# A change to a kernel

A Trainium2 kernel in Tile. Each change is traced through the code before it is run; then its result is given, and at the end why.

## The inputs

From the reference program:

~~~python
D_MODEL = 2048
BATCH = 1
SEQ = 1024
DEPTH = 1
D_MIX = D_MODEL
POOL_WIDTH = D_MIX // 2
N_POOL_GROUPS = 4
POOL_GROUP_WIDTH = POOL_WIDTH // N_POOL_GROUPS
POOL_WINDOWS = (2, 4, 8, 16)
ATTN_WIDTH = D_MIX - POOL_WIDTH
HEAD_DIM = 128
N_HEADS = ATTN_WIDTH // HEAD_DIM
N_KV_HEADS = 2
HEAD_GROUP = N_HEADS // N_KV_HEADS
IDX_HEADS = 16
IDX_DIM = 64
TOPK_MAX = 256
ATTN_BLOCK = 128
N_BUCKETS = 32
MAX_DISTANCE = 128
N_GROUPS = 4
EXPERTS_PER_GROUP = 8
N_EXPERTS = N_GROUPS * EXPERTS_PER_GROUP
TOPK_EXPERTS = 2
D_EXPERT = D_MODEL // 4
MOE_BLOCK = 128
EPS = 1e-6
NEG_INF = -1e30
P_IN = (POOL_WIDTH + N_HEADS * HEAD_DIM + 2 * N_KV_HEADS * HEAD_DIM
        + IDX_HEADS * IDX_DIM + IDX_DIM + IDX_HEADS)
kernel_name = "hybrid_pool_dsa_hmoe_block"
_drawn_inputs = setup_inputs
def setup_inputs(seed: int = 0) -> dict:
    key = jax.random.key(seed)
    ks = jax.random.split(key, 20)
    f32 = jnp.float32
    nrm = lambda k, shape, sc: jax.random.normal(k, shape, f32) * sc
    return {
        "x": nrm(ks[0], (BATCH, SEQ, D_MODEL), 1.0),
        "c": nrm(ks[1], (BATCH, D_MODEL), 1.0),
        "w_ada": nrm(ks[2], (DEPTH, D_MODEL, 6 * D_MODEL), 0.5 * D_MODEL ** -0.5),
        "b_ada": nrm(ks[3], (DEPTH, 6 * D_MODEL), 0.02),
        "g_mix": 1.0 + nrm(ks[4], (DEPTH, D_MODEL), 0.05),
        "w_in": nrm(ks[5], (DEPTH, D_MODEL, P_IN), D_MODEL ** -0.5),
        "w_pool": nrm(ks[6], (DEPTH, N_POOL_GROUPS, POOL_GROUP_WIDTH, POOL_GROUP_WIDTH), POOL_GROUP_WIDTH ** -0.5),
        "pool_scale": 1.0 + nrm(ks[7], (DEPTH, POOL_WIDTH), 0.1),
        "rel_bias": nrm(ks[8], (N_BUCKETS, N_HEADS), 0.5),
        "w_out": nrm(ks[9], (DEPTH, D_MIX, D_MODEL), D_MIX ** -0.5),
        "g_ffn": 1.0 + nrm(ks[10], (DEPTH, D_MODEL), 0.05),
        "w_group": nrm(ks[11], (DEPTH, D_MODEL, N_GROUPS), D_MODEL ** -0.5),
        "b_group": nrm(ks[12], (DEPTH, N_GROUPS), 0.01),
        "w_router": nrm(ks[13], (DEPTH, D_MODEL, N_EXPERTS), D_MODEL ** -0.5),
        "b_router": nrm(ks[14], (DEPTH, N_EXPERTS), 0.01),
        "w_gate": nrm(ks[15], (DEPTH, N_EXPERTS, D_MODEL, D_EXPERT), D_MODEL ** -0.5),
        "w_up": nrm(ks[16], (DEPTH, N_EXPERTS, D_MODEL, D_EXPERT), D_MODEL ** -0.5),
        "w_down": nrm(ks[17], (DEPTH, N_EXPERTS, D_EXPERT, D_MODEL), D_EXPERT ** -0.5),
        "g_final": 1.0 + nrm(ks[18], (D_MODEL,), 0.05),
    }
def setup_inputs(seed=0):
    import zlib
    import numpy as np
    out = dict(_drawn_inputs(seed))
    spreads = {}
    factors = {'g_mix': 3.957, 'rel_bias': 4.409, 'g_ffn': 3.101, 'b_group': 8.0, 'b_router': 8.0}
    for name, (base, spread) in spreads.items():
        noise = np.random.default_rng([zlib.crc32(name.encode()), seed]).standard_normal(out[name].shape)
        drawn = base * np.exp(spread * noise) if base else spread * noise
        out[name] = __import__('jax').numpy.asarray(drawn.astype(out[name].dtype))
    for name, factor in factors.items():
        out[name] = (out[name] * factor).astype(out[name].dtype)
    return out
~~~

## The kernel

This version passes the check below. Parts that the changes do not touch are left out, as marked.

~~~python
import math
from collections import deque
from contextlib import ExitStack
import concourse.bass as bass
import concourse.tile as tile
from concourse import mybir
from concourse._compat import with_exitstack
F32 = mybir.dt.float32
F32R = mybir.dt.float32r
BF16 = mybir.dt.bfloat16
I32 = mybir.dt.int32
AF = mybir.ActivationFunctionType
OP = mybir.AluOpType
AX = mybir.AxisListType
PSUM = bass.MemoryType.PSUM
DRAM = bass.MemoryType.DRAM
P = 128
D = 2048
KT = D // P
S = 1024
HT = 512
NB = S // P
# ... lines 23 to 27 left out
CAP, CAP2, NBIG = 112, 64, 16
NE = 32
# ... lines 30 to 36 left out
def t5_steps():
    out, nxt = [], 1
    for rel in range(16, 129):
        b = int(math.log(rel / 16) / math.log(8) * 16 + 1e-9)
        while nxt <= b and nxt <= 15:
# ... lines 42 to 44 left out
class Later:
# ... lines 46 to 50 left out
    def pump(self, amount):
        self.credit += amount
        while self.q and self.credit > 0:
            c, fn = self.q.popleft()
# ... lines 55 to 58 left out
    def drain(self):
        while self.q:
            self.q.popleft()[1]()
@with_exitstack
def hybrid_block(ctx, tc, x, c, w_ada, b_ada, g_mix, w_in, w_pool, pool_scale, rel_bias, w_out,
# ... lines 64 to 71 left out
    def scratch(name, shape, dt=F32):
        return dram.tile(shape, dt, name=name)
    qT_d = [scratch(f"qT_d{i}", [1024, S]) for i in range(2)]
    yT_d = scratch("yT_d", [1024, S])
    oT_d = scratch("oT_d", [1024, S])
    kT_d = [scratch(f"kT_d{i}", [256, S]) for i in range(2)]
    v_d = [scratch(f"v_d{i}", [S, 256]) for i in range(2)]
# ... lines 79 to 85 stand in the diff
    last = tc.keep_in_program_order
    def mm_ps():
        return psum.tile([P, 512], F32, name="mm", bufs=4)
    def tr_ps():
        return psum.tile([P, 512], F32, name="tr", bufs=4)
    def split(hi, lo, src, pin=None):
        for i in (nc.scalar.copy(hi, src), nc.vector.tensor_sub(lo, src, hi.bitcast(F32))):
            if pin:
                pin(i)
    def mm3(o, a, b, first, final, pin=None):
        i = nc.tensor.matmul(o, a[0], b[0], start=first, stop=False)
        if pin:
            pin(i)
        nc.tensor.matmul(o, a[0], b[1], start=False, stop=False)
        nc.tensor.matmul(o, a[1], b[0], start=False, stop=final)
    ident = cst.tile([P, P], F32, name="ident")
    before = cst.tile([P, P], BF16, name="before")
# ... lines 103 to 106 left out
    pid = cst.tile([P, 1], F32, name="pid")
    nc.gpsimd.iota(pid, pattern=[[0, 1]], base=0, channel_multiplier=1,
                   allow_small_or_imprecise_dtypes=True)
    def rstd(r, ss):
        n = r.shape[-1]
        nc.vector.tensor_scalar(r, ss, 1.0 / D, EPS, op0=OP.mult, op1=OP.add)
# ... lines 113 to 117 left out
        nc.vector.tensor_scalar(z, z, -0.5, 1.5, op0=OP.mult, op1=OP.add)
# ... lines 119 to 131 left out
    with ExitStack() as es:
# ... lines 133 to 135 left out
        for hf in (1, 0):
# ... lines 137 to 142 left out
        wst = es.enter_context(tc.tile_pool(name="wst", bufs=2))
        ev = es.enter_context(tc.tile_pool(name="ev", bufs=4))
        sm = es.enter_context(tc.tile_pool(name="sm", bufs=3))
        jp = wst.tile([P, P], I32, name="jp", tag="wraw")
        nc.gpsimd.iota(jp, pattern=[[1, P]], base=0, channel_multiplier=-1)
        nc.vector.tensor_scalar(ident, jp, 0.0, None, op0=OP.is_equal)
        nc.vector.tensor_scalar(before, jp, 0.0, None, op0=OP.is_gt)
        def evt():
            return ev.tile([P, 528], F32, name="ev")
        def load_w(col0, k0, nk, w):
            wt = max(w, P)
            raw = wst.tile([P, nk, wt], F32, name="wraw")
# ... lines 155 to 175 left out
        def tick(rate, at, of, fill, cols=1):
# ... lines 177 to 180 left out
        def col(col0, rate, fill=(), bank=mm_ps, by_half=False, ps=None, width=P, pin=None, t0=0):
            ps = ps or [bank(), bank()]
            fill = list(fill)
# ... lines 184 to 198 left out
        def key(g, fill=()):
# ... lines 200 to 212 left out
        def pool_mix(pl, g, wp, ps, bank):
            w = WIN[g]
            wph, wpl = wp
            us, zs = {}, [None, None]
# ... lines 217 to 223 left out
            def mix(hf, i):
# ... lines 225 to 247 left out
                if hf == 0:
                    cn = sm.tile([P, 16], F32, name="cn")
                    nc.gpsimd.iota(cn, pattern=[[1, 16]], base=1, channel_multiplier=0,
                                   allow_small_or_imprecise_dtypes=True)
# ... lines 252 to 257 left out
        def pair(g, bank, rate=0, fill=(), before=None):
            fill = list(fill)
# ... lines 260 to 277 left out
        def pool_fill(g, wp, ps, pl, bank, at=(1, 8, 11, 14, 22, 26)):
# ... lines 279 to 293 left out
        for t in range(NB):
# ... lines 295 to 306 left out
            for k2 in range(KT // 2):
                pt = tr_ps()
# ... lines 309 to 326 left out
        for hf in range(2):
# ... lines 328 to 338 left out
        def scaled(k_):
# ... lines 340 to 342 left out
            pa = tr_ps()
# ... lines 344 to 424 left out
        ps = pair(3, mm_ps, before=ahead)
# ... lines 426 to 428 left out
        ps = pair(2, tr_ps, fill=f)
# ... lines 430 to 432 left out
        ps = col(C_KI, RATE, f, width=80)
# ... lines 434 to 547 left out
        with e1:
            ix = e1.enter_context(tc.tile_pool(name="ix", bufs=1, reuse_waits="tile"))
# ... lines 550 to 575 left out
            def score(m, ps):
                held = {}
                def stack(a, hf):
                    r0 = a * 64
# ... lines 580 to 607 left out
            for m in range(8):
                fill = score(m, nxt)
# ... lines 610 to 615 left out
            for b in range(NB):
                dg = sc[b][:, b * P:(b + 1) * P]
                nc.gpsimd.affine_select(dg, dg, pattern=[[-1, P]], compare_op=OP.is_ge, fill=NEG,
                                        base=0, channel_multiplier=1)
            topk(range(2, NB), (6, 7))
        with ExitStack() as e1:
# ... lines 622 to 634 left out
            def bucket():
# ... lines 636 to 640 left out
                nc.gpsimd.iota(rl, pattern=[[-1, 384]], base=255, channel_multiplier=0,
                               allow_small_or_imprecise_dtypes=True)
# ... lines 643 to 654 left out
            def value(hf):
# ... lines 656 to 663 left out
                for t in range(0, 4, 2):
# ... lines 665 to 668 left out
                    r0 = hf * HT + t * P
# ... lines 670 to 696 left out
    def pool_of(es, name):
        return es.enter_context(tc.tile_pool(name=name, bufs=1, reuse_waits="tile"))
    wp0 = [pool_of(wo1, f"wo0_{i}") for i in range(4)]
    wp1 = wo1.enter_context(tc.tile_pool(name="wo1", bufs=1, reuse_waits="tile"))
    def out_chunk(k0, n4, pool):
        raw = wp1.tile([P, 2, 512], F32, name="oraw", bufs=2)
# ... lines 703 to 715 left out
    with ExitStack() as es:
        kv = es.enter_context(tc.tile_pool(name="kv", bufs=1, reuse_waits="tile"))
        lg = es.enter_context(tc.tile_pool(name="lg", bufs=1, reuse_waits="tile"))
# ... lines 719 to 737 left out
        def probs(b, g):
# ... lines 739 to 742 left out
            for hh in range(4):
# ... lines 744 to 748 left out
                st = lg.tile([P, 3], F32, name="st", bufs=4)
# ... lines 750 to 771 left out
        def weigh(b, g, pr):
            po = tr_ps()
            for s_ in range(b + 1):
                pt = tr_ps()
                for hh in range(4):
                    nc.tensor.transpose(pt[:, hh * P:(hh + 1) * P], pr[hh][:, s_ * P:(s_ + 1) * P], ident)
                ph = lg.tile([P, 512], F32R, name="pTh", bufs=2)
                pl_ = lg.tile([P, 512], F32R, name="pTl", bufs=2)
                split(ph, pl_, pt)
                gs = slice(g * P, (g + 1) * P)
                mm3(po, tuple(t[:, s_ % 4, gs] for t in vv[s_ // 4]), (ph, pl_), s_ == 0, s_ == b)
            oe = lg.tile([P, 512], F32, name="oe", bufs=2)
            nc.scalar.copy(oe, po)
# ... lines 785 to 787 left out
        def row_load(i):
            r, ns = i // 4, slice(i % 4 * 512, (i % 4 + 1) * 512)
            a = at.tile([P, 512], F32, name="ra", bufs=2)
            nc.sync.dma_start(a, acc_d[r * P:(r + 1) * P, ns])
            accs[i] = a
        def row_sum(i):
            r, n0 = i // 4, i % 4 * 512
            ro = at.tile([P, 512], F32, name="ro")
            nc.sync.dma_start(ro[0:1, :], b_ada[(r + 2) * D + n0:(r + 2) * D + n0 + 512].rearrange("(o n) -> o n", o=1))
            pa = tr_ps()
            last(nc.tensor.matmul(pa[:32, :], ones, accs.pop(i), start=True, stop=True))
            nc.vector.tensor_add(ro[0:1, :], ro[0:1, :], pa[0:1, :])
# ... lines 800 to 803 left out
        for i, (b, g) in enumerate(order):
# ... lines 805 to 824 left out
    def row_bc(t, src):
        last(nc.sync.dma_start(t, bass.AP(tensor=src.tensor, offset=src.offset, ap=[[0, P], [1, src.shape[-1]]])))
    rt = ctx.enter_context(tc.tile_pool(name="rt", bufs=1, side="right", reuse_waits="tile"))
    oh = rt.tile([P, 2, NB, NE], F32, name="oh")
    gt = rt.tile([P, 2, NB], F32, name="gt")
    rk = rt.tile([P, 2, NB], F32, name="rk")
    cnt = rt.tile([P, NE], F32, name="cnt")
# ... lines 832 to 837 stand in the diff
        wp3 = [pool_of(es, f"wo3_{i}") for i in range(4)]
        wo = es.enter_context(tc.tile_pool(name="wo", bufs=1, reuse_waits="tile"))
        gt1 = wo.tile([P, D], F32, name="gt1")
        a2 = wo.tile([P, D], F32, name="a2")
        sh2 = wo.tile([P, D], F32, name="sh2")
        wr = wo.tile([P, KT, 36], F32, name="wr")
        br = wo.tile([P, 36], F32, name="br")
# ... lines 845 to 851 stand in the diff
            return wo.tile([P, 512], F32, name="we", bufs=3)
        def small(name, *shape):
            return wo.tile([P, *shape], F32, name=name, bufs={"ssq": 2, "lg": 2, "m": 4}.get(name, 1))
        def bc(ap, *shape):
            return ap.to_broadcast([P, *shape])
        def mixed(a):
            return a.rearrange("t (p k) -> t k p", k=4)
        def tiled(a):
            return a.rearrange("t (k p) -> t k p", k=4)
        def mod_rows():
            r1, r2, g2 = [wo.tile([P, D], F32, name="g", bufs=4) for _ in range(3)]
            row_bc(r1, row_d[1])
            row_bc(r2, row_d[2])
            row_bc(g2, g_ffn)
            for c0 in range(0, D, 512):
                cs_ = slice(c0, c0 + 512)
# ... lines 868 to 873 stand in the diff
                nc.tensor.transpose(pt[:, j * P:(j + 1) * P], src[:, j * P:(j + 1) * P], ident)
            hT = wo.tile([P, 4, P], F32, name="h2T", bufs=2)
            nc.scalar.copy(hT, pt.rearrange("p (a b) -> p a b", b=P))
            return hT
        def logits(po, hT, n4):
            for j in range(4):
                nc.tensor.matmul(po, hT[:, j, :], wr[:, n4 * 4 + j, :], start=(j == 0), stop=(j == 3))
        def rows_of(t, src):
            last(nc.sync.dma_start(t, src.rearrange("(k p) -> k p", p=P)))
        def const_logits():
            po = tr_ps()
            for n4 in range(4):
                logits(po[:, n4 * 36:(n4 + 1) * 36], columns(sh2[:, n4 * 512:(n4 + 1) * 512]), n4)
            for n4 in range(4):
                nc.vector.tensor_add(br, br, po[:, n4 * 36:(n4 + 1) * 36])
        def first_max(dst, val, n):
            m, tmp, m2 = small("m", 4), small(f"tmp{n}", 4, n), small("m2", 4)
            nc.vector.tensor_reduce(m, val, axis=AX.X, op=OP.max)
            nc.vector.tensor_tensor(tmp, val, bc(m[:, :, None], 4, n), op=OP.is_equal)
            nc.vector.tensor_tensor(tmp, tmp, bc(nm[:, None, NE - n:], 4, n), op=OP.mult)
# ... lines 894 to 907 stand in the diff
            g4, e32 = lg[:, :, :4], lg[:, :, 4:].rearrange("p t (g e) -> p t g e", g=NG)
            o4 = small("o4", 4, 4)
            mg = first_max(o4, g4, 4)
            ex, sx = small("ex", 4, 4), small("sx", 4)
            nc.vector.tensor_tensor(ex, g4, bc(mg[:, :, None], 4, 4), op=OP.subtract)
            nc.scalar.activation(ex, ex, AF.Exp)
            nc.vector.tensor_scalar(o4, o4, 1.0, -NEG, op0=OP.subtract, op1=OP.mult)
            em = small("em", 4, NE)
            for t in range(4):
                nc.vector.tensor_tensor(em[:, t, :].rearrange("p (g e) -> p g e", g=NG), e32[:, t],
                                        bc(o4[:, t, :, None], NG, 8), op=OP.add)
            m1 = first_max(oh[:, 0, ht, :], em, NE)
            nc.vector.tensor_reduce(sx, ex, axis=AX.X, op=OP.add)
            nc.vector.scalar_tensor_tensor(em, oh[:, 0, ht, :], GONE, em, op0=OP.mult, op1=OP.add)
            m2 = first_max(oh[:, 1, ht, :], em, NE)
# ... lines 923 to 925 left out
            nc.vector.scalar_tensor_tensor(g0, d2, 1.0, sx, op0=OP.add, op1=OP.mult)
            nc.vector.reciprocal(gt[:, 0, ht], g0)
            nc.vector.tensor_mul(gt[:, 1, ht], gt[:, 0, ht], d2)
        def tables(hf):
            ht = slice(hf * 4, hf * 4 + 4)
            ab = abs_[hf]
            nc.vector.tensor_add(ab, oh[:, 0, ht, :], oh[:, 1, ht, :])
            pp = tr_ps()
            for t in range(4):
                seen = [abs_[i // 4][:, i % 4, :] for i in range(hf * 4 + t)]
                for i, v in enumerate(seen):
# ... lines 937 to 943 stand in the diff
                nc.vector.tensor_tensor(scr, pp[:, :P].rearrange("p (t e) -> p t e", e=NE), oh[:, j, ht, :], op=OP.mult)
                nc.vector.tensor_reduce(rk[:, j, ht], scr, axis=AX.X, op=OP.add)
                nc.vector.tensor_tensor(sel[:, j], bc(slot[:, None, :], 4, P), bc(rk[:, j, ht, None], 4, P),
                                        op=OP.is_equal)
# ... lines 948 to 967 stand in the diff
                q = nc.tensor.matmul(pc[:, :NE], onesb, abs_[i // 4][:, i % 4, :], start=(i == 0), stop=(i == NB - 1))
                if i == 0:
                    last(q)
            nc.vector.tensor_copy(cnt, pc[:, :NE])
        def accum(mix, ps, n4, k_from, k_to, mid=None):
            late = 4 if k_to == KT else 0
            for k0 in range(k_from, k_to - late, 2):
# ... lines 975 to 977 left out
                for t in range(4):
                    tt = slice(t * P, (t + 1) * P)
# ... lines 980 to 982 left out
            if late:
                cks = [out_chunk(KT - 4, n4, wp2), out_chunk(KT - 2, n4, wp1)]
                for t in range(4):
                    tt = slice(t * P, (t + 1) * P)
# ... lines 987 to 990 left out
        def load_x(hf, st, n4):
            ns = slice(n4 * 512, (n4 + 1) * 512)
            for t in range(4):
                xc = st["x"][n4, t] = wo.tile([P, 512], F32, name="xc", bufs=8)
                r0 = (hf * 4 + t) * P
                last(nc.sync.dma_start(xc, x[r0:r0 + P, ns]))
        def residual(hf, st, ps, n4):
            ns = slice(n4 * 512, (n4 + 1) * 512)
            for t in range(4):
                fast = nc.vector if hf and n4 == 3 else nc.gpsimd
                r0 = (hf * 4 + t) * P
                e = wot()
                nc.vector.tensor_mul(e, ps[t], gt1[:, ns])
                x1 = st["x"].pop((n4, t))
                fast.tensor_add(x1, x1, e)
                e2_ = wot()
                nc.scalar.activation(e2_, x1, AF.Square, accum_out=st["ssq"][:, t, n4:n4 + 1])
# ... lines 1008 to 1013 stand in the diff
            for t in range(4):
                logits(po[:, t * 36:(t + 1) * 36], columns(st["g"][t][:, n4 * 512:(n4 + 1) * 512]), n4)
            pv = po[:, :144].rearrange("p (t n) -> p t n", n=36)
            if n4 == 0:
                nc.vector.tensor_copy(st["lg"], pv)
            else:
# ... lines 1020 to 1032 stand in the diff
            mix = [load_mix(hf, k, (wp0 + wp3)[k // 2]) for k in range(KT)]
            st = {"x": {}, "g": [None] * 4, "ssq": small("ssq", 4, 4), "lg": small("lg", 4, 36)}
            banks = [[(tr_ps if n4 % 2 else mm_ps)() for _ in range(4)] for n4 in range(2 if hf == 0 else 0)]
            for n4 in range(len(banks)):
                accum(mix, banks[n4], n4, 0, 8)
            for n4 in range(4):
                if n4 < len(banks):
                    ps = banks[n4]
                    accum(mix, ps, n4, 8, KT)
                else:
                    ps = [mm_ps() for _ in range(4)]
                    accum(mix, ps, n4, 0, KT, (lambda: score(st, n4 - 1)) if hf and n4 else None)
                load_x(hf, st, n4)
                if hf == 0 and n4 == 0:
                    row_bc(gt1, row_d[0])
                    mod_rows()
                    for c4 in range(4):
                        for w, cs_ in ((w_group, slice(0, 4)), (w_router, slice(4, 36))):
                            last(nc.sync.dma_start(wr[:, c4 * 4:c4 * 4 + 4, cs_], w[c4 * 512:(c4 + 1) * 512, :]
# ... lines 1052 to 1056 left out
                if n4 >= 2 or hf:
# ... lines 1058 to 1060 left out
                    if hf == 0 and n4 == 2:
                        const_logits()
                        score(st, 0)
                    if n4 and not hf:
                        score(st, n4 - 1)
                residual(hf, st, ps, n4)
            if hf == 0:
                def pend(st=st):
                    score(st, 3)
                    finish(0, st)
            else:
                score(st, 3)
                finish(1, st)
    wo1.close()
    def gather(A, idx, rows=CAP, fill=False):
# ... lines 1076 to 1107 stand in the diff
            yield xT
    def weight_chunks(wg, wu, wd):
        for w in (wg, wu):
            for k0 in range(0, KT, 4):
                yield w[k0 * P:(k0 + 4) * P, :].rearrange("(p k) n -> p k n", k=4)
        for k in range(4):
            yield wd[k * P:(k + 1) * P, :].rearrange("p (a n) -> p a n", n=512)
    def load(A, src):
        raw = A.raw()
# ... lines 1117 to 1122 stand in the diff
            split(hi, lo, raw[:, i:i + 2, :], pin)
            out += [(hi[:, j, :], lo[:, j, :]) for j in range(2)]
            pin = None
        return out
    def hidden(A, chunks, xh, xl, nxt=None):
        pgu = []
        for _ in range(2):
            ps, k = mm_ps(), 0
            for k0 in range(0, KT, 4):
                for w in halves(A, chunks()):
                    mm3(ps, (xh[:, k, :], xl[:, k, :]), w, k == 0, k == KT - 1)
                    k += 1
            pgu.append(ps)
        wd0 = halves(A, chunks())
# ... lines 1137 to 1140 left out
        res = list(nxt())[-1] if nxt else None
        pt = tr_ps()
        for k in range(4):
            nc.tensor.transpose(pt[:, k * P:(k + 1) * P], sg[:, k * P:(k + 1) * P], ident)
        ah, al = A.ah(), A.al()
        split(ah, al, pt.rearrange("p (a b) -> p a b", b=P))
        return ah, al, wd0, res
    def gated(y, py, gate, gt2, n4):
        ns = slice(n4 * 512, (n4 + 1) * 512)
        nc.vector.scalar_tensor_tensor(y[:, ns], py, gate, gt2[:, ns], op0=OP.mult, op1=OP.mult)
    def expert(A, chunks, gt2, cols, gate, nxt=None):
        ah, al, w, res = hidden(A, chunks, *cols, nxt)
        py = [mm_ps() for _ in range(4)]
        for k in range(4):
            if k:
                w = halves(A, chunks(), last if k == 1 else None)
# ... lines 1157 to 1162 left out
    def few(A, chunks, gt2, xT, gate, nxt):
        pf = tr_ps()
        sums = [A.sg(), A.us()]
        sig, aT = A.sig(), A.aT()
        def fold(i):
            for f in range(4):
                nc.tensor.matmul(pf[:, (i * 4 + f) * CAP2:(i * 4 + f + 1) * CAP2], sums[i][:, f * P:(f + 1) * P], folds,
                                 start=True, stop=True)
        for i in range(2):
            ps, k = mm_ps(), 0
            for k0 in range(0, KT, 4):
                raw = chunks()
                for j in range(4):
                    h = k % 2 * CAP2
                    nc.tensor.matmul(ps[h:h + CAP2, :], xT[:, k, :], raw[:, j, :], start=(k < 2), stop=(k >= KT - 2))
                    k += 1
                if i == 1 and k0 == 4:
                    fold(0)
                    nc.scalar.activation(sig, pf[:, :4 * CAP2], AF.Sigmoid)
                    nc.vector.tensor_mul(sig, sig, pf[:, :4 * CAP2])
            nc.scalar.copy(sums[i][:, :256], ps[:, :256])
# ... lines 1184 to 1188 left out
        nc.vector.tensor_mul(aT.rearrange("p a b -> p (a b)"), sig, pf[:, 4 * CAP2:])
        for res in steps:
            pass
        py = [mm_ps() for _ in range(2)]
        for k in range(4):
            raw = chunks()
            for n4 in range(4):
                h = n4 % 2 * CAP2
                nc.tensor.matmul(py[n4 // 2][h:h + CAP2, :], aT[:, k, :], raw[:, n4, :], start=(k == 0), stop=(k == 3))
        y = A.y()
        for n4 in range(4):
            h, ns = slice(n4 % 2 * CAP2, n4 % 2 * CAP2 + CAP2), slice(n4 * 512, (n4 + 1) * 512)
            nc.vector.scalar_tensor_tensor(y[:CAP2, ns], py[n4 // 2][h, :], gate[h], gt2[h, ns], op0=OP.mult, op1=OP.mult)
        return y, res
    def scatter(y, idx, rows=CAP):
        nc.gpsimd.indirect_dma_start(out=ya_d, out_offset=bass.IndirectOffsetOnAxis(ap=idx[:rows], axis=0),
                                     in_=y[:rows], in_offset=None, compute_op=OP.add,
                                     bounds_check=S - 1, oob_is_err=False)
    class Tiles:
        def __init__(self, x, raws, bufs):
            self.x, self.raws, self.bufs, self.n, self.h = x, raws, bufs, 0, 0
            self.m = self.halves = None
        def xg(self):
# ... lines 1212 to 1217 stand in the diff
            return self.x.tile([P, 4, P], F32R, name="ah")
        def aT(self):
            return self.x.tile([P, 4, CAP2], F32, name="aT", tag="ah")
        def al(self):
            return self.m.tile([P, 4, P], F32R, name="al")
        def sig(self):
            return self.m.tile([P, 4 * CAP2], F32, name="sig", tag="al")
        def xh(self):
            return self.m.tile([P, KT, P], F32R, name="xh")
        def xT(self):
            return self.m.tile([P, KT, CAP2], F32, name="xT", tag="xh")
        def xl(self):
            return self.m.tile([P, KT, P], F32R, name="xl")
        def y(self):
            return self.m.tile([P, D], F32, name="y", bufs=self.bufs)
        def raw(self):
            self.n += 1
            pool, bufs = self.raws[(self.n - 1) % len(self.raws)]
            return pool.tile([P, 4, 512], F32, name="raw", bufs=bufs)
        def hilo(self):
            self.h += 1
            pool, bufs = self.halves[(self.h - 1) % len(self.halves)]
# ... lines 1240 to 1252 stand in the diff
    mx = pool_of(mo_, "mx")
    mh = pool_of(mo_, "mh")
    r47 = [pool_of(mo_, f"raw{i}") for i in range(4, 8)]
    mg = pool_of(mo_, "mg")
    A = Tiles(mx, [(p_, 1) for p_ in r03 + r47 + [mx]], 2)
    gt2 = mg.tile([P, D], F32, name="gt2")
    spread(gt2, gt2r)
    def weights_of(r):
        if r == 0:
            return weight_chunks(w_gate[0], w_up[0], w_down[0])
        e = nc.values_load(ordi[0:1, r:r + 1], engines=[mybir.EngineType.SP], min_val=0, max_val=NE - 1)
        return weight_chunks(*[w[bass.ds(e, 1)].rearrange("o a b -> (o a) b") for w in (w_gate, w_up, w_down)])
    seq = [0, NBIG, NBIG + 1]
    for r in range(1, NBIG - 1):
        seq += [r, r + NBIG + 1]
    seq.append(NBIG - 1)
    assert sorted(seq) == list(range(NE))
# ... lines 1270 to 1278 stand in the diff
    NOV = 24
# ... lines 1280 to 1291 stand in the diff
        flag = ov.tile([NE, NE], BF16, name="flag")
        cap = ov.tile([P, NE], F32, name="cap")
        nc.vector.scalar_tensor_tensor(key, cnt, float(NE), kb, op0=OP.mult, op1=OP.add)
        nc.vector.scalar_tensor_tensor(own, key[:NE], 1.0, ident[:NE, :NE], op0=OP.mult, op1=OP.mult,
                                       accum_out=place[:, 0:1])
        nc.vector.tensor_scalar(own, key[:NE], place[:, 0:1], 0.0, op0=OP.is_gt, op1=OP.add, accum_out=place[:, 1:2])
        nc.vector.tensor_scalar(place[:, 2:3], place[:, 1:2], float(NBIG), None, op0=OP.is_ge)
# ... lines 1299 to 1322 stand in the diff
        oj = ov.tile([P, NOV], F32, name="oj")
        oi = ov.tile([P, NOV], I32, name="oi")
        nc.gpsimd.iota(od, pattern=[[1, NOV]], base=0, channel_multiplier=0, allow_small_or_imprecise_dtypes=True)
        nov = nc.values_load(ni[0:1, 0:1], min_val=0, max_val=NOV - 1)
        with tc.For_i(0, nov, 1) as it:
            with ExitStack() as e2:
# ... lines 1329 to 1334 stand in the diff
                nc.vector.tensor_tensor(le, le, nb[:, None, :].to_broadcast([P, NOV, NE]), op=OP.mult)
                nc.vector.tensor_reduce(oj, le, axis=AX.X, op=OP.add)
                nc.vector.tensor_sub(oj, od, oj)
                nc.vector.tensor_scalar(oi, oe_, float(NE - 1), None, op0=OP.min)
                ej = lp.tile([P, 3], F32, name="ej")
                nc.vector.tensor_copy(ej[:, 0:1], oe_[:, bass.ds(it, 1)])
                nc.vector.tensor_copy(ej[:, 2:3], oj[:, bass.ds(it, 1)])
                ex_ = nc.values_load(oi[0:1, bass.ds(it, 1)], engines=[mybir.EngineType.SP], min_val=0,
                                     max_val=NE - 1)
                oh1 = lp.tile([P, NE], F32, name="oh1")
# ... lines 1345 to 1351 stand in the diff
                        scr = lp.tile([P, NE], F32, name="oscr")
                        mm_ = lp.tile([P, 2], F32, name="omm")
                        nc.vector.scalar_tensor_tensor(scr, oh1, 1.0, oh[:, j, t, :], op0=OP.mult, op1=OP.mult,
                                                       accum_out=mm_[:, 0:1])
                        nc.vector.tensor_sub(mm_[:, 1:2], rk[:, j, t:t + 1], ej[:, 1:2])
                        sel = lp.tile([P, P], F32, name="osel")
                        nc.vector.tensor_scalar(sel, slot, mm_[:, 1:2], mm_[:, 0:1], op0=OP.is_equal, op1=OP.mult)
# ... lines 1359 to 1376 stand in the diff
                scatter(y, ix)
    m = pool_of(mo_, "mo")
# ... lines 1379 to 1396 stand in the diff
        return early.popleft() if early else load(A, next(srcs))
    def gather_of(i):
        return gather(A, pidx[:, seq[i]:seq[i] + 1], CAP if seq[i] < NBIG else CAP2, i == 1)
# ... lines 1400 to 1406 stand in the diff
        y, cols = (expert if big else few)(A, chunks, gt2, cols, pgat[:, r:r + 1], nxt)
        scatter(y, pidx[:, r:r + 1], CAP if big else CAP2)
    r_last = seq[-1]
    ah, al, w, _ = hidden(A, chunks, *cols)
    ids, pick = A.xg()[:, :S], A.xg().bitcast(F32R)[:, :S]
    sid = m.tile([P, 1], F32, name="sid")
    nc.gpsimd.iota(ids, pattern=[[1, S]], base=0, channel_multiplier=0, allow_small_or_imprecise_dtypes=True)
    nc.vector.tensor_copy(sid, pidx[:, r_last:r_last + 1])
    nc.vector.tensor_scalar(pick, ids, sid, None, op0=OP.is_equal)
    wd = [chunks() for _ in range(3)]
    xts = []
    for t in range(NB):
        xts.append(A.raw().rearrange("p a n -> p (a n)"))
        nc.sync.dma_start(xts[t], ya_d[t * P:(t + 1) * P, :])
    ss = m.tile([P, NB, 4], F32, name="ss")
    rr = m.tile([P, NB, 4], F32, name="rr")
    ys = []
    py = [mm_ps() for _ in range(4)]
    for k in range(4):
        if k:
            w = halves(A, wd[k - 1], last if k == 1 else None)
        for n4 in range(4):
            mm3(py[n4], (ah[:, k, :], al[:, k, :]), w[n4], k == 0, k == 3)
    gf = A.xg()
# ... lines 1431 to 1438 left out
    def add_rows(t, n4):
        ns = slice(n4 * 512, (n4 + 1) * 512)
        pz = (mm_ps if n4 > 1 else tr_ps)()
        for i, v in enumerate(ys[n4]):
            nc.tensor.matmul(pz, pick[:CAP, t * P:(t + 1) * P], v[:CAP], start=(i == 0), stop=(i == 1))
        last(nc.vector.tensor_add(xts[t][:, ns], xts[t][:, ns], pz))
        nc.scalar.activation(A.sg(), xts[t][:, ns], AF.Square, accum_out=ss[:, t, n4:n4 + 1])
    def norm_steps(t):
# ... lines 1447 to 1449 left out
        for _ in range(1):
            yield
        last(nc.vector.tensor_reduce(v, ss[:, t, :], axis=AX.X, op=OP.add))
        yield
        last(nc.vector.tensor_scalar(v, v, 1.0 / D, EPS, op0=OP.mult, op1=OP.add))
        nc.scalar.sqrt(y_, v)
        yield
        yield
        last(nc.vector.reciprocal(y_, y_))
        yield
        last(nc.vector.scalar_tensor_tensor(z, y_, y_, v, op0=OP.mult, op1=OP.mult))
        yield
        last(nc.vector.tensor_scalar(z, z, -0.5, 1.5, op0=OP.mult, op1=OP.add))
        yield
        last(nc.vector.tensor_mul(r, y_, z))
        yield
        if t % 2:
            nc.scalar.mul(xt, xt, r)
# ... lines 1468 to 1502 left out
~~~

## The check

Each version is built for the chip and then run in the instruction-level simulator with its race detector on. The run must end, and the outputs must be finite and agree with the reference within bounds. A version can fail by a data race, a semaphore race, a deadlock, NaN or inf, wrong values, a read of memory that it has not written, or a refusal by the build. The simulator fills memory that was never written with NaN and refuses most reads of bytes that still belong to an earlier tile. Tile gives a tile its slot at its first write; tiles of one tag take their slots in the order in which the code first writes them, while other ready work may be reordered; a deadlock over slots is found when the kernel is built. The race detector takes semaphore waits and drains, with what follows from them, as order. Queue order serves between TensorE's matmuls and transposes, except in the row-tile case below; on another engine it does not order a compute instruction's write after an earlier compute instruction's read, whatever the distance. It also counts as data races, when nothing orders them, two engines on one PSUM bank and 32-partition quadrant, reads included; two matmuls from different row tiles of one tiling mode into one bank and quadrant; and two Pool instructions in which different Q7 cores both read or both write the same 16 partitions, the cores being counted from each operand's start partition. A wait on an engine's compute instruction covers its earlier compute instructions. Most reads of SBUF or PSUM bytes last written under another tensor's name are refused, padding included.

## Change 1, to the kernel above

~~~diff
--- before.py
+++ after.py
@@ -79,7 +79,7 @@
     tb_d = scratch("tb_d", [NH, P * 384])
     row_d = scratch("row_d", [4, D])
     acc_d = scratch("acc_d", [4 * P, D])
-    h2_d = scratch("h2_d", [S, D])
+    h2_d = scratch("h2_d", [S + 1, D])
     ya_d = scratch("ya_d", [S, D])
     cst = ctx.enter_context(tc.tile_pool(name="cst", bufs=1))
     psum = ctx.enter_context(tc.tile_pool(name="psum", bufs=1, space=PSUM))
@@ -832,6 +832,10 @@
     sidx = rt.tile([P, NE], I32, name="sidx")
     sidf = rt.tile([P, NE], F32, name="sidf")
     sgat = rt.tile([P, NE], F32, name="sgat")
+    srs = rt.tile([P, NE], F32, name="srs")
+    rtok = rt.tile([P, NB], F32, name="rtok")
+    shift_in = rt.tile([P, 1], F32, name="shift_in")
+    nc.vector.tensor_scalar(shift_in, pid, 0.0, None, op0=OP.is_equal)
     gt2r, gfr = [rt.tile([KT, P], F32, name=n) for n in ("gt2r", "gfr")]
     with ExitStack() as es:
         wp2 = pool_of(es, "wo2")
@@ -845,7 +849,7 @@
         nm = wo.tile([P, NE], F32, name="nm")
         slot = wo.tile([P, P], F32, name="slot")
         tokn = wo.tile([P, NB], F32, name="tokn")
-        nc.gpsimd.iota(slot, pattern=[[1, P]], base=0, channel_multiplier=0, allow_small_or_imprecise_dtypes=True)
+        nc.gpsimd.iota(slot, pattern=[[1, P]], base=-1, channel_multiplier=0, allow_small_or_imprecise_dtypes=True)
         nc.gpsimd.iota(nm, pattern=[[-1, NE]], base=NE, channel_multiplier=0, allow_small_or_imprecise_dtypes=True)
         nc.gpsimd.iota(tokn, pattern=[[P, NB]], base=-S, channel_multiplier=1, allow_small_or_imprecise_dtypes=True)
         def wot():
@@ -868,6 +872,7 @@
                 nc.gpsimd.tensor_copy(tiled(sh2[:, cs_]), mixed(r1[:, cs_]))
                 nc.vector.scalar_tensor_tensor(tiled(a2[:, cs_]), mixed(r2[:, cs_]), 1.0, mixed(g2[:, cs_]), op0=OP.add,
                                                op1=OP.mult)
+            nc.sync.dma_start(h2_d[S:S + 1, :], sh2[0:1, :])
         def columns(src):
             pt = tr_ps()
             for j in range(4):
@@ -894,14 +899,14 @@
             nc.vector.tensor_reduce(m2, tmp, axis=AX.X, op=OP.max)
             nc.vector.tensor_tensor(dst, tmp, bc(m2[:, :, None], 4, n), op=OP.is_equal)
             return m
-        tb0 = wo.tile([P, 96], F32, name="tb0")
+        tb0 = wo.tile([P, P], F32, name="tb0")
         abs_ = [wo.tile([P, 4, NE], BF16, name=f"ab{hf}") for hf in range(2)]
         def router(hf, st):
             ht = slice(hf * 4, hf * 4 + 4)
             ss, r = small("ss", 4), small("r", 4)
             nc.vector.tensor_reduce(ss, st["ssq"], axis=AX.X, op=OP.add)
             rstd(r, ss)
-            st["r"] = r
+            nc.gpsimd.tensor_copy(rtok[:, ht], r)
             lg = st["lg"]
             nc.vector.tensor_tensor(lg, lg, bc(r[:, :, None], 4, 36), op=OP.mult)
             nc.vector.tensor_tensor(lg, lg, bc(br[:, None, :], 4, 36), op=OP.add)
@@ -937,7 +942,7 @@
                     nc.tensor.matmul(pp[:, t * NE:(t + 1) * NE], onesb, v, start=(i == 0), stop=False)
                 nc.tensor.matmul(pp[:, t * NE:(t + 1) * NE], before, ab[:, t, :], start=not seen, stop=True)
             sel = wo.tile([P, 2, 4, P], F32, name="sel")
-            rv = [wo.tile([P, 512], F32, name="rv", tag="xc", bufs=8)[:, :384].rearrange("p (t a e) -> p t a e", t=4, a=3)
+            rv = [wo.tile([P, 512], F32, name="rv", tag="xc", bufs=8).rearrange("p (t a e) -> p t a e", t=4, a=4)
                   for _ in range(2)]
             for j in range(2):
                 scr = small("scr", 4, NE)
@@ -948,20 +953,22 @@
                 nc.vector.tensor_tensor(rv[j][:, :, 0, :], oh[:, j, ht, :], bc(tokn[:, ht, None], 4, NE), op=OP.mult)
                 nc.vector.tensor_tensor(rv[j][:, :, 1, :], oh[:, j, ht, :], bc(gt[:, j, ht, None], 4, NE), op=OP.mult)
                 nc.scalar.copy(rv[j][:, :, 2, :], oh[:, j, ht, :])
+                nc.gpsimd.tensor_tensor(rv[j][:, :, 3, :], oh[:, j, ht, :], bc(rtok[:, ht, None], 4, NE), op=OP.mult)
             pa = tr_ps()
             for i in range(8):
                 j, t = i // 4, i % 4
-                nc.tensor.matmul(pa[:, :96], sel[:, j, t, :], rv[j][:, t].rearrange("p a b -> p (a b)"),
+                nc.tensor.matmul(pa[:, :P], sel[:, j, t, :], rv[j][:, t].rearrange("p a b -> p (a b)"),
                                  start=(i == 0), stop=(i == 7))
             if hf == 0:
-                nc.vector.tensor_copy(tb0, pa[:, :96])
+                nc.vector.tensor_copy(tb0, pa[:, :P])
                 return
             dmp = small("dmp", NE)
-            nc.vector.tensor_add(tb0, tb0, pa[:, :96])
-            nc.vector.tensor_scalar(dmp, tb0[:, 64:], -1.0, 1.0, op0=OP.mult, op1=OP.add)
+            nc.vector.tensor_add(tb0, tb0, pa[:, :P])
+            nc.vector.tensor_scalar(dmp, tb0[:, 64:96], -1.0, 1.0, op0=OP.mult, op1=OP.add)
             nc.vector.tensor_scalar(dmp, dmp, pid, float(S), op0=OP.mult, op1=OP.add)
             nc.vector.tensor_add(sidf, dmp, tb0[:, :32])
             nc.vector.tensor_copy(sidx, sidf)
+            nc.vector.tensor_copy(srs, tb0[:, 96:])
             nc.vector.tensor_copy(sgat, tb0[:, 32:64])
             pc = tr_ps()
             for i in range(NB):
@@ -1008,6 +1015,7 @@
                 if n4 == 0:
                     st["g"][t] = wo.tile([P, D], F32, name="g", bufs=4)
                 fast.tensor_mul(tiled(st["g"][t][:, ns]), mixed(x1), tiled(a2[:, ns]))
+                nc.sync.dma_start(h2_d[r0:r0 + P, ns], st["g"][t][:, ns])
                 nc.sync.dma_start(ya_d[r0:r0 + P, ns], x1)
         def score(st, n4):
             po = tr_ps()
@@ -1020,13 +1028,6 @@
                 nc.vector.tensor_add(st["lg"], st["lg"], pv)
         def finish(hf, st):
             router(hf, st)
-            for t in range(4):
-                g = st["g"][t]
-                nc.scalar.mul(g, g, st["r"][:, t:t + 1])
-                for ns, eng in ((slice(0, 512), nc.vector), (slice(512, D), nc.gpsimd)):
-                    eng.tensor_add(g[:, ns], g[:, ns], sh2[:, ns])
-                r0 = (hf * 4 + t) * P
-                nc.sync.dma_start(h2_d[r0:r0 + P, :], g)
             tables(hf)
         pend = None
         for hf in range(2):
@@ -1076,32 +1077,37 @@
         xg = A.xg()
         if fill:
             nc.gpsimd.memset(xg, 0.0)
+            nc.sync.dma_start(xg[0:1, :], h2_d[S:S + 1, :])
         nc.gpsimd.indirect_dma_start(out=xg[:rows], out_offset=None, in_=h2_d,
                                      in_offset=bass.IndirectOffsetOnAxis(ap=idx[:rows], axis=0),
                                      bounds_check=S - 1, oob_is_err=False)
         return xg
-    def columns_in_steps(A, xg, pin=None):
-        xh, xl = A.xh(), A.xl()
+    def scale_of(A, col, n=P):
+        r = A.scale()
+        nc.vector.tensor_scalar(r[:, :n], ident[:, :n], col, shift_in, op0=OP.mult, op1=OP.add)
+        return r[:, :n]
+    def columns_in_steps(A, xg, col, pin=None):
+        xh, xl, r = A.xh(), A.xl(), scale_of(A, col)
         for k4 in range(4):
             pt = tr_ps()
             for j in range(4):
                 k = k4 * 4 + j
-                i = nc.tensor.transpose(pt[:, j * P:(j + 1) * P], xg[:, k * P:(k + 1) * P], ident)
+                i = nc.tensor.matmul(pt[:, j * P:(j + 1) * P], xg[:, k * P:(k + 1) * P], r, start=True, stop=True)
                 if pin and k == 0:
                     pin(i)
             ks = slice(k4 * 4, k4 * 4 + 4)
             split(xh[:, ks, :], xl[:, ks, :], pt.rearrange("p (a b) -> p a b", b=P))
             yield xh, xl
-    def columns_of(A, xg):
-        return list(columns_in_steps(A, xg))[-1]
-    def few_columns_in_steps(A, xg, pin=None):
-        xT = A.xT()
+    def columns_of(A, xg, col):
+        return list(columns_in_steps(A, xg, col))[-1]
+    def few_columns_in_steps(A, xg, col, pin=None):
+        xT, r = A.xT(), scale_of(A, col, CAP2)
         for k8 in range(2):
             pt = tr_ps()
             for j in range(8):
                 k = k8 * 8 + j
-                i = nc.tensor.transpose(pt[:, j * CAP2:(j + 1) * CAP2], xg[:CAP2, k * P:(k + 1) * P],
-                                        ident[:CAP2, :CAP2])
+                i = nc.tensor.matmul(pt[:, j * CAP2:(j + 1) * CAP2], xg[:CAP2, k * P:(k + 1) * P], r[:CAP2, :], start=True,
+                                     stop=True)
                 if pin and k == 0:
                     pin(i)
             nc.scalar.copy(xT[:, k8 * 8:k8 * 8 + 8, :], pt.rearrange("p (a b) -> p a b", b=CAP2))
@@ -1117,6 +1123,8 @@
         nc.sync.dma_start(raw, src)
         return raw
     def halves(A, raw, pin=None):
+        if isinstance(raw, list):
+            return raw
         out = []
         for i in (0, 2):
             hi, lo = A.hilo()
@@ -1212,6 +1220,8 @@
             return self.x.tile([P, D], F32, name="xg", bufs=self.bufs)
         def sg(self):
             return self.x.tile([P, DE], F32, name="sg")
+        def scale(self):
+            return self.x.tile([P, P], F32, name="scale")
         def us(self):
             return self.m.tile([P, DE], F32, name="us")
         def ah(self):
@@ -1240,13 +1250,11 @@
             return [pool.tile([P, 2, 512], F32R, name=n, bufs=bufs) for n in ("hi", "lo")]
     def spread(dst, row):
         for c4 in range(4):
-            ps = tr_ps()
+            ps = mm_ps()
             for j in range(4):
-                i = nc.tensor.matmul(ps[:, j * P:(j + 1) * P],
-                                     ident[:KT, c4 * 4 + j:c4 * 4 + j + 1].to_broadcast([KT, P]), row,
-                                     start=True, stop=True)
-                if c4 + j == 0:
-                    last(i)
+                nc.tensor.matmul(ps[:, j * P:(j + 1) * P],
+                                 ident[:KT, c4 * 4 + j:c4 * 4 + j + 1].to_broadcast([KT, P]), row,
+                                 start=True, stop=True)
             nc.scalar.copy(dst[:, c4 * 512:(c4 + 1) * 512], ps)
     mo_ = ctx.enter_context(ExitStack())
     r03 = [pool_of(mo_, f"raw{i}") for i in range(4)]
@@ -1270,9 +1278,12 @@
     srcs = (c_ for r in seq for c_ in weights_of(r))
     early = deque(load(A, next(srcs)) for _ in range(9))
     x0 = gather(A, sidx[:, 0:1], fill=True)
+    A.halves = [(mh, 2), (mh, 2)]
+    early[0] = halves(A, early[0])
     ordi = mg.tile([1, NE], I32, name="ordi")
     pidx = mg.tile([P, NE], I32, name="pidx")
     pgat = mg.tile([P, NE], F32, name="pgat")
+    prs = mg.tile([P, NE], F32, name="prs")
     folds = mg.tile([P, CAP2], F32, name="folds")
     moved = mg.tile([NE, NE], F32, name="moved")
     nc.gpsimd.tensor_add(folds, ident[:, :CAP2], ident[:, CAP2:])
@@ -1280,12 +1291,12 @@
     with ExitStack() as es:
         ov = pool_of(es, "ov")
         slot = ov.tile([P, P], F32, name="slot")
-        nc.gpsimd.iota(slot, pattern=[[1, P]], base=0, channel_multiplier=0, allow_small_or_imprecise_dtypes=True)
+        nc.gpsimd.iota(slot, pattern=[[1, P]], base=-1, channel_multiplier=0, allow_small_or_imprecise_dtypes=True)
         ei = ov.tile([P, NE], F32, name="ei")
         kb = ov.tile([P, NE], F32, name="kb")
         nc.gpsimd.iota(ei, pattern=[[1, NE]], base=0, channel_multiplier=0, allow_small_or_imprecise_dtypes=True)
         nc.gpsimd.iota(kb, pattern=[[-1, NE]], base=NE - 1, channel_multiplier=0, allow_small_or_imprecise_dtypes=True)
-        nc.gpsimd.memset(kb[:, 0:1], float(2 * S * NE))
+        nc.vector.memset(kb[:, 0:1], float(2 * S * NE))
         key = ov.tile([P, NE], F32, name="key")
         own = ov.tile([NE, NE], F32, name="own")
         place = ov.tile([NE, 3], F32, name="place")
@@ -1299,24 +1310,21 @@
         nc.vector.tensor_scalar(flag, ident[:NE, :NE], place[:, 2:3], None, op0=OP.mult)
         pk = tr_ps()
         last(nc.tensor.matmul(pk[:, :NE], onesb[:NE, :], flag, start=True, stop=True))
-        nc.vector.tensor_scalar(cap, pk[:, :NE], float(CAP2 - CAP), float(CAP), op0=OP.mult, op1=OP.add)
+        nc.vector.tensor_scalar(cap, pk[:, :NE], float(CAP2 - CAP), float(CAP - 1), op0=OP.mult, op1=OP.add)
         nc.vector.tensor_scalar(moved, ei[:NE], place[:, 1:2], None, op0=OP.is_equal)
         over = ov.tile([P, NE], F32, name="over")
         nc.vector.tensor_sub(over, cnt, cap)
+        NJ = -(-(S - CAP2) // (CAP - 1)) + 1
+        thr = ov.tile([P, NJ], F32, name="thr")
+        nc.gpsimd.iota(thr, pattern=[[CAP - 1, NJ]], base=0, channel_multiplier=0, allow_small_or_imprecise_dtypes=True)
+        past = ov.tile([P, NE, NJ], F32, name="past")
+        nf = ov.tile([P, 1], F32, name="nf")
+        ni = ov.tile([P, 1], I32, name="ni")
+        nc.vector.tensor_tensor(past, over[:, :, None].to_broadcast([P, NE, NJ]),
+                                thr[:, None, :].to_broadcast([P, NE, NJ]), op=OP.is_gt)
+        nc.vector.tensor_reduce(nf, past.rearrange("p e j -> p (e j)"), axis=AX.X, op=OP.add)
+        nc.vector.tensor_copy(ni, nf)
         nb = ov.tile([P, NE], F32, name="nb")
-        nc.vector.tensor_scalar(nb, over, 0.0, None, op0=OP.is_gt)
-        for j in range(1, -(-(S - CAP2) // CAP)):
-            nc.vector.scalar_tensor_tensor(nb, over, float(j * CAP), nb, op0=OP.is_gt, op1=OP.add)
-        ce = nb
-        d = 1
-        while d < NE:
-            c2 = ov.tile([P, NE], F32, name=f"ce{d}")
-            nc.vector.tensor_copy(c2[:, :d], ce[:, :d])
-            nc.vector.tensor_add(c2[:, d:], ce[:, d:], ce[:, :NE - d])
-            ce = c2
-            d *= 2
-        ni = ov.tile([P, 1], I32, name="ni")
-        nc.vector.tensor_copy(ni, ce[:, NE - 1:NE])
         le = ov.tile([P, NOV, NE], F32, name="le")
         od = ov.tile([P, NOV], F32, name="od")
         oe_ = ov.tile([P, NOV], F32, name="oe")
@@ -1329,6 +1337,15 @@
                 lp = e2.enter_context(tc.tile_pool(name="lp", bufs=1))
                 B = Tiles(lp, [(lp, 1)], 1)
                 B.m, B.halves = lp, [(lp, 1)]
+                nc.vector.tensor_reduce(nb, past, axis=AX.X, op=OP.add)
+                ce = nb
+                d = 1
+                while d < NE:
+                    c2 = lp.tile([P, NE], F32, name=f"ce{d}")
+                    nc.vector.tensor_copy(c2[:, :d], ce[:, :d])
+                    nc.vector.tensor_add(c2[:, d:], ce[:, d:], ce[:, :NE - d])
+                    ce = c2
+                    d *= 2
                 nc.vector.tensor_tensor(le, ce[:, None, :].to_broadcast([P, NOV, NE]),
                                         od[:, :, None].to_broadcast([P, NOV, NE]), op=OP.is_le)
                 nc.vector.tensor_reduce(oe_, le, axis=AX.X, op=OP.add)
@@ -1345,7 +1362,7 @@
                 scr = lp.tile([P, NE], F32, name="oscr")
                 nc.vector.tensor_scalar(oh1, ei, ej[:, 0:1], None, op0=OP.is_equal)
                 nc.vector.scalar_tensor_tensor(scr, oh1, 1.0, cap, op0=OP.mult, op1=OP.mult, accum_out=ej[:, 1:2])
-                nc.vector.scalar_tensor_tensor(ej[:, 1:2], ej[:, 2:3], float(CAP), ej[:, 1:2], op0=OP.mult, op1=OP.add)
+                nc.vector.scalar_tensor_tensor(ej[:, 1:2], ej[:, 2:3], float(CAP - 1), ej[:, 1:2], op0=OP.mult, op1=OP.add)
                 pt_ = tr_ps()
                 for t in range(NB):
                     for j in range(2):
@@ -1359,18 +1376,20 @@
                         rv = lp.tile([P, 4], F32, name="orv")
                         nc.vector.tensor_scalar(rv[:, 0:1], pid, float(t * P - S), None, op0=OP.add)
                         nc.vector.tensor_copy(rv[:, 1:2], gt[:, j, t:t + 1])
-                        nc.vector.memset(rv[:, 2:4], 1.0)
+                        nc.vector.memset(rv[:, 2:3], 1.0)
+                        nc.vector.tensor_copy(rv[:, 3:4], rtok[:, t:t + 1])
                         nc.tensor.matmul(pt_[:, :4], sel, rv, start=(t == 0 and j == 0),
                                          stop=(t == NB - 1 and j == 1))
-                od_ = lp.tile([P, 4], F32, name="odm")
+                od_ = lp.tile([P, 5], F32, name="odm")
                 ix = lp.tile([P, 1], I32, name="oix")
                 nc.vector.tensor_copy(od_[:, 1:2], pt_[:, 1:2])
                 nc.vector.tensor_scalar(od_[:, 2:3], pt_[:, 2:3], -1.0, 1.0, op0=OP.mult, op1=OP.add)
                 nc.vector.tensor_scalar(od_[:, 3:4], od_[:, 2:3], pid, float(S), op0=OP.mult, op1=OP.add)
                 nc.vector.tensor_add(ix, od_[:, 3:4], pt_[:, 0:1])
+                nc.vector.tensor_copy(od_[:, 4:5], pt_[:, 3:4])
                 g2_ = lp.tile([P, D], F32, name="og2")
                 row_bc(g2_, row_d[3])
-                cols = columns_of(B, gather(B, ix, fill=True))
+                cols = columns_of(B, gather(B, ix, fill=True), od_[:, 4:5])
                 parts = iter(list(weight_chunks(*[w[bass.ds(ex_, 1)].rearrange("o a b -> (o a) b")
                                                   for w in (w_gate, w_up, w_down)])))
                 y, _ = expert(B, lambda: load(B, next(parts)), g2_, cols, od_[:, 1:2])
@@ -1379,18 +1398,19 @@
     A.m, A.halves = m, [(mh, 2), (mh, 2), (m, 2), (m, 2)]
     A.raws += [(m, 4)] * 4
     early.extend(load(A, next(srcs)) for _ in range(3))
-    cols = columns_of(A, x0)
-    flip = A.us()[:NE, :2 * P].rearrange("e (a p) -> e a p", p=P)
+    cols = columns_of(A, x0, srs[:, 0:1])
+    flip = A.us()[:NE, :3 * P].rearrange("e (a p) -> e a p", p=P)
     pt = tr_ps()
-    for i, t in enumerate((sidf, sgat)):
+    for i, t in enumerate((sidf, sgat, srs)):
         nc.tensor.transpose(pt[:NE, i * P:(i + 1) * P], t, ident)
-    nc.scalar.copy(flip, pt[:NE, :2 * P].rearrange("e (a p) -> e a p", p=P))
+    nc.scalar.copy(flip, pt[:NE, :3 * P].rearrange("e (a p) -> e a p", p=P))
     pm = tr_ps()
-    for i in range(2):
+    for i in range(3):
         nc.tensor.matmul(pm[:, i * NE:(i + 1) * NE], flip[:, i, :], moved, start=True, stop=True)
-    nc.tensor.matmul(pm[:NE, 2 * NE:3 * NE], pid[:NE, 0:1].to_broadcast([NE, NE]), moved, start=True, stop=True)
-    nc.vector.tensor_copy(ordi, pm[0:1, 2 * NE:3 * NE])
+    nc.tensor.matmul(pm[:NE, 3 * NE:4 * NE], pid[:NE, 0:1].to_broadcast([NE, NE]), moved, start=True, stop=True)
+    nc.vector.tensor_copy(ordi, pm[0:1, 3 * NE:4 * NE])
     nc.vector.tensor_copy(pidx, pm[:, :NE])
+    nc.vector.tensor_copy(prs, pm[:, 2 * NE:3 * NE])
     nc.vector.tensor_copy(pgat, pm[:, NE:2 * NE])
     nc.vector.tensor_copy(pgat[CAP2:, NBIG:], pm[:CAP2, NE + NBIG:2 * NE])
     def chunks():
@@ -1400,7 +1420,8 @@
     xgs = deque([gather_of(1)])
     for i in range(NE - 1):
         def nxt(i=i):
-            yield from (columns_in_steps if seq[i + 1] < NBIG else few_columns_in_steps)(A, xgs.popleft(), last)
+            yield from (columns_in_steps if seq[i + 1] < NBIG else few_columns_in_steps)(
+                A, xgs.popleft(), prs[:, seq[i + 1]:seq[i + 1] + 1], last)
             if i + 2 < NE:
                 xgs.append(gather_of(i + 2))
         big, r = seq[i] < NBIG, seq[i]
~~~

### Trace

1. Hunks in order.
 - `h2_d` grows to S+1 rows.
 - `rt` gains `srs`, `rtok`, `shift_in`.
 - `slot` iotas start at -1, in `wo` and in `ov`.
 - `mod_rows` stores `sh2[0:1]` to row S.
 - `tb0`, `rv` and `pa` go from 96 to 128 columns; `rtok` takes the rstd values.
 - `residual` stores raw g to `h2_d`; `finish` loses its scale, shift and store.
 - `gather` with fill also loads row 0; transposes become matmuls against `scale_of`.
 - `halves` accepts lists; a `scale` tag appears in `mx` and `lp`.
 - `spread` takes `mm_ps` and drops its pin; `early[0]` is split early into `mh`.
 - Overflow: `cap` is CAP-1, and `past`/`thr`/`nf` replace the `nb` chain, whose prefix sum moves into the loop.
 - `prs` comes from a third transpose and matmul.

2. Does the shifted slot still address the right rows? With base -1, column n holds n-1, so in `tables` rank q lands in slot q+1 and slot 0 matches none. In slot 0 `tb0` is 0, `dmp` = 1, then 1·0+S = S. `bounds_check=S - 1` skips S although row S now exists. Empty slot p has S+p, also skipped. The last slot of a big expert, 111, holds rank 110; `cap` = 111, so overflow starts at rank 111. For a small one -48+111 = 63, and slot 63 holds rank 62. Nothing is dropped. Overflow block j starts at cap + j·111, using `float(CAP - 1)`; its slots 1..111 cover 111 ranks. The steps agree.

3. The algebra: r[p,n] = ident·rs[p] + (p==0). The matmul gives xg[n,k]·rs[n] + xg[0,k]. Outside the overflow loop row 0 is `sh2`, and rs[0] = 0 since slot 0 selects no token. There column 0 becomes `sh2` itself; its gate is 0 and its index is skipped. Stored g is x1·a2, the removed `scalar.mul` by r is rs[n], and the removed add is row 0. Column layout: `sh2` and g are both written through `tiled`, so row S and the token rows share the permutation. Outside the overflow loop the value matches the old h2.

4. Who keeps row 0 in later gathers? `xg` has two slots in A. `x0` fills one, `gather_of(1)` (`i == 1`) the other. For i = 2 the slot of x0 returns, and the indirect DMA skips index S in row 0. Could the read be refused as belonging to an earlier tile? The rows come under the same name, "xg", and before the change rows 112..127 of unfilled tiles and skipped rows were already read by `xg[:, k * P:(k + 1) * P]` in exactly this manner. Row 0 is one more skipped row. Small gathers cover 64 rows, and the few-matmul reads only `xg[:CAP2]`. Stale rows are finite and meet rs = 0. Rows 112..127 are the fill's zeros. No other tag writes those two slots; `ids`, `pick` and `gf`, which are `xg` tiles too, come after the last columns.

5. Is row S written before it is read? The DMA stands after the `c0` loop, so all four `sh2` chunks precede it, and `h2_d` is a tracked tile, so x0's row load waits for it. The fill order memset, row DMA, indirect DMA consists of overlapping writes to one tile; Tile puts waits between them. Token rows are written for n4 = 0..3 in both halves, r0 from 0 to 896, under the `h2_d` name.

6. Removed `finish` block: its waits were on g's mul/add and the store. g now goes out per chunk; `score` still reads g unmodified. The next half's g tile needs the DMA and the transposes to end, which its release includes. `st["r"]` has no remaining printed reader.

7. `rtok[:, ht]` is copied by Pool in `router`, read by Pool in `tables`, and by VectorE in the loop. All start at partition 0, so each Q7 core keeps its own 16 partitions. `rv` at 4·4·32 = 512 fills its tile; a = 3 is written by the new Pool product, a = 0..2 as before. `tb0[:, 64:96]` keeps the count, `tb0[:, 96:]` gives `srs`. `srs` lies in `rt` and outlives `wo`.

8. Operands of `scale_of`: two [P,1] F32 scalars, all at partition 0, legal. The few form writes `r[:, :64]` and reads `r[:CAP2, :]`. The new matmuls are F32 by F32, 8×64 or 4×128 columns in one bank. Each is a lone start=True group: the Trainium skill says `first_mm` clears bits, not data, so earlier column blocks keep their values. Row tiles inside one bank are equal (all K=128, or all K=64).

9. `pm`: three results at columns 0..95, the order at 96..127. `pt` uses 384 of 512 and `flip` 384 of DE = 512. `prs` reads 64:96, `ordi` 96:128. Consistent.

10. Overflow count: NJ = 9+1 = 10, thresholds 0..999; over is at most 1024-63 = 961, past at most nine (0..888). `nf` sums NE·NJ, equal to the final prefix. `nb` is now first written inside the loop, before `ce = nb` reads it; `le` and `oe_` are likewise first written there. With nov = 0 nobody reads it. `od_` has 5 columns; 0:1 is unwritten and unread. `rv[:, 2:3]` and `3:4` are both written before the matmul.

11. Early split: `hilo` calls 1 and 2 take `(mh, 2)`, its two pairs. After the list grows to four, h = 2 and 3 go to `m`, then h = 4 returns to `mh`, after the first chunk's matmuls. `A.m` is None then, but `halves` does not touch it. `seq[0]` = 0 is big, so `hidden` receives the list and `halves` returns it. A wait cycle? The split depends only on raw 0 and free slots.

12. `spread` in `mm_ps`: four tiles, first written after the last half's mm tiles; those are released by `residual`. `last` removal only frees order. No cycle appears.

13. Space at the tail, bytes: raws 65536; mx 16384+8192+2048+2048+512 = 29184; mh 16384; mg 8192+512+256+128 = 9088; mo 16384+2048+2048+16384+32768+16384+288 = 86304; rt 3904. The sum is 210400. Printed `cst` adds 800; `ones` and `onesb`, whose lines are left out, likely under 768. About 211968 against about 212,800, so about 800 bytes are left. The Trainium skill gives only ≈208 KiB usable, so this remains a risk. The loop with `ov` and `lp` stays lower, near 200 KB. The `wo` phase cannot be formed from printed lines; it grows by about 320 bytes.

14. Weighing: outside the overflow loop slots, indices, shift row and scales agree, and no unordered pair was found. The riskiest new access is row 0 of later `xg` tiles, kept by skipped index S and filled in both slots by `fill=True` and `i == 1`. Next comes the tight SBUF tail. The forecast is a pass, with space as the main doubt.

Verdict before the run: it passes the check (chance of passing: 81 in 100).

### Result

The version read memory that it had not written, or went out of bounds.

~~~text
RuntimeError: Attempt to read data for sbuf tensor xg_16199 (id: 3127) accessed memory that's potentially conflicting with
  - xg_15809 (line 1220, id: 3061)
~~~

## Trying a fix

The read of `xg_16199` met bytes that still belong to `xg_15809`; both come from line 1220, `xg` in `Tiles`. With two buffers, tile i follows tile i-2. The number gap likely fits i = 1 and 3. `seq[3]` is 1, the first big expert gathered with `fill=False`. Its indirect DMA names `xg[:rows]`, rows 0..111, while the change's matmul reads `xg[:, k * P:(k + 1) * P]`, 128 rows. Rows 112..127 were last written by the memset of tile 1. Step 4 took the old transposes' pass as cover for this read. The small tile i = 2 read only 64 rows, all inside its DMA's output. A repair must read only rows the gather names. Cutting the contraction to `CAP` does so for every caller without another fill; the few form is already cut.

~~~diff
--- before.py
+++ after.py
@@ -1093,5 +1093,6 @@
             for j in range(4):
                 k = k4 * 4 + j
-                i = nc.tensor.matmul(pt[:, j * P:(j + 1) * P], xg[:, k * P:(k + 1) * P], r, start=True, stop=True)
+                i = nc.tensor.matmul(pt[:, j * P:(j + 1) * P], xg[:CAP, k * P:(k + 1) * P], r[:CAP, :], start=True,
+                                     stop=True)
                 if pin and k == 0:
                     pin(i)
~~~

The matmul now reads the 112 rows that each big gather names. All 128 output columns are still written: columns 112..127 receive only row 0, the shift, as before, and `scatter` drops them. Space and waits are unchanged. The remaining risk is row 0, which the DMA skips: if skipped rows count as unwritten, the same message returns. The likely clean read of tile 2, which skipped it too, speaks against that. The bounds stay untested. Chance of passing: 76 in 100.

The patched version passed the check.

The run confirms that the 128-row contraction was the fault; row 0 and the SBUF total passed too. It does not settle which positions collided, and the patched version was not run on a chip. The patch cures the fault: the foreign rows are no longer read, no order is added and nothing is given up. "A repair must read only rows the gather names" is too strong: filling each tile would also do. No other printed place needs it.

## Why change 1 failed

The check's own rule decides: most reads of bytes last written under another tensor's name are refused. Before the change `nc.tensor.transpose` read the same 128 rows and passed, so that form was evidently let through. By the printed code a chip would not be harmed: rows 112..127 keep the memset zeros, and in `r` they are nonzero only in columns 112..127, which `scatter` and `v[:CAP]` leave out.

The trace in hindsight. Step 4 reached the place and closed it wrongly: rows 112..127 "were already read by `xg[:, k * P:(k + 1) * P]` in exactly this manner". The manner had changed, from `nc.tensor.transpose` to `nc.tensor.matmul`, and the passing code was taken as leave for both. Its other ground, "The rows come under the same name, "xg"", is false: the name is a tag, and each `tile()` call is a separate tensor.

The same step says stale rows "meet rs = 0". For an expert with more than 111 tokens, slots 112..127 of `srs` hold ranks from 111 on, so `r` need not be zero there; the result is safe because the rows are zero and those columns are dropped. Row 0, named the riskiest access, is inside `xg[:rows]`; the patched version still reads it and passed. The space doubt in step 13 did not come true in the patched version.

To carry over. When a transpose becomes a matmul with a computed operand, compare the contracted partitions with the rows written under that very tile, not its tag; a zero multiplier does not excuse reading an earlier tile's rows in this check.
